# A change to a kernel

A Trainium2 kernel in raw Bass. Each change is traced through the code before it is run; then its result is given, and at the end why.

## The inputs

From the reference program:

~~~python
D_MODEL = 2048
BATCH = 1
SEQ = 256
DEPTH = 1
N_MIXERS = 2
N_A_LAYERS = (DEPTH + N_MIXERS - 1) // N_MIXERS
N_B_LAYERS = DEPTH // N_MIXERS
HGRN_EXPAND = 128
HGRN_HEADS = D_MODEL // HGRN_EXPAND
HGRN_KEY_DIM = HGRN_HEADS * HGRN_EXPAND
HGRN_HEAD_V = D_MODEL // HGRN_HEADS
CHUNK = 64
CONV_WIDTH = 3
FFN_DIM = 5632
EPS = 1e-6
HEAD_DIM = 128
SB_HEADS = D_MODEL // (2 * HEAD_DIM)
GDN_HEADS = D_MODEL // (2 * HEAD_DIM)
SB_WIDTH = SB_HEADS * HEAD_DIM
GDN_WIDTH = GDN_HEADS * HEAD_DIM
D_MIX = SB_WIDTH + GDN_WIDTH
N_IN = 3 * SB_WIDTH + 4 * GDN_WIDTH + 2 * GDN_HEADS
SB_BLOCK = 128
SHORT_CONV = 4
N_MEM = 256
X_HEADS = 4
X_HEAD_DIM = 128
X_WIDTH = X_HEADS * X_HEAD_DIM
D_FF = (11 * D_MODEL) // 4
FFN_CONV = 3
_drawn_inputs = setup_inputs
def setup_inputs(seed=0):
    out = dict(first_inputs(seed))
    for name, value in second_inputs(seed + 1).items():
        if name != "x":
            out[name + "_2"] = value
    return out
def setup_inputs(seed=0):
    import zlib
    import numpy as np
    out = dict(_drawn_inputs(seed))
    spreads = {}
    factors = {'hgrn_gnorm': 3.05,
     'norm_post_mix': 3.175,
     'norm_pre_ffn': 3.008,
     'norm_post_ffn': 4.327,
     'mix_norm_2': 5.502,
     'gdn_norm_2': 8.0,
     'xattn_norm_2': 8.0,
     'mem_norm_2': 8.0,
     'ffn_norm_2': 6.218,
     'ffn_conv_bias_2': 6.364,
     'final_norm_2': 2.807}
    for name, (base, spread) in spreads.items():
        noise = np.random.default_rng([zlib.crc32(name.encode()), seed]).standard_normal(out[name].shape)
        drawn = base * np.exp(spread * noise) if base else spread * noise
        out[name] = __import__('jax').numpy.asarray(drawn.astype(out[name].dtype))
    for name, factor in factors.items():
        out[name] = (out[name] * factor).astype(out[name].dtype)
    return out
~~~

## The kernel

This version passes the check below. Parts that the changes do not touch are left out, as marked.

~~~python
from contextlib import ExitStack
import numpy as np
import concourse.bass as bass
from concourse import mybir
F32 = mybir.dt.float32
F32R = mybir.dt.float32r
U8 = mybir.dt.uint8
ALU = mybir.AluOpType
ACT = mybir.ActivationFunctionType
AXX = mybir.AxisListType.X
P = 128
T = 256
D = 2048
DT = D // P
F = 5632
FT = F // P
EPS = 1e-6
HEADS = 16
SLOTS = 4
# ... lines 20 to 22 left out
VEC_PARTS = [("pre_mix", DT), ("post_mix", DT), ("pre_ffn", DT), ("post_ffn", DT), ("mix", DT),
# ... lines 24 to 26 left out
VEC_AT, VEC_N = {}, 0
# ... lines 28 to 38 left out
BLOCK_AT, GROUP_AT, _b, _g = {}, {}, 0, 0
for _name, _n in STREAM:
    BLOCK_AT[_name], GROUP_AT[_name] = _b, _g
# ... lines 42 to 44 left out
WIDE_AT = {"hgout": 0, "down1": 8, "mixout": 12, "xo": 20, "down2": 24}
NORMS = ("n1", "n2", "n3", "n4", "n5", "n8", "n10", "n12")
class Steps:
    def __init__(self, sem, names):
        self.sem, self.names, self.n = sem, names, len(names)
    def count(self, name, turn=0):
        return self.n * turn + self.names.index(name) + 2
# ... lines 52 to 55 left out
        self.sem, self.names = sem, names
    def count(self, name):
        return self.names.index(name) + 1
# ... lines 59 to 61 left out
def pause(n):
    for _ in range(n):
        yield
# ... lines 65 to 71 left out
def build(nc, xT, memT, stream, tail, vecs, gates, consts, masks, outT):
    ctx = ExitStack()
    with ctx:
        def sb(name, shape, dt=F32, stack=None):
            return (stack or ctx).enter_context(nc.sbuf_tensor(name, shape, dt))
        def sem(name):
            return ctx.enter_context(nc.semaphore(name))
# ... lines 79 to 86 left out
        rr = sb("rr", [P, T])
        lnr = sb("lnr", [P, T])
        sst = sb("sst", [P, len(NORMS), 4, 2])
        ss2 = sb("ss2", [P, len(NORMS), 2, 2])
        rc = sb("rc", [P, len(NORMS), 2])
# ... lines 92 to 97 left out
        mt = m[:].rearrange("p (f c n) t -> p f c (n t)", f=4, c=2)
        grow = memr[:, DT // 2:].rearrange("p a t -> p (a t)")
# ... lines 100 to 168 left out
        acc = ctx.enter_context(nc.psum_tensor("acc", [P, 4, 512], F32))
        ps = ctx.enter_context(nc.psum_tensor("ps", [P, 4, 512], F32))
        raw_in = [sem(f"raw_in{b}") for b in range(SLOTS)]
# ... lines 172 to 175 left out
        evac = sem("evac")
        chunk_done = sem("chunk_done")
        chunk_out = sem("chunk_out")
# ... lines 179 to 181 left out
        row_in, grow_in = sem("row_in"), sem("grow_in")
        nA, nV, nP = [], [], []
        nA += [f"n7_sq{c}" for c in range(4)] + ["n7_ln", "n7_r"] + [f"n7_hi{c}" for c in range(4)]
        nP += ["n7_ssq"]
        nV += [f"n7_{w}" for w in ("add0", "add1", "add2", "h0", "h1", "h2", "lo0", "h3", "lo1", "lo2", "lo3")]
        norm_act = Steps(sem("norm_act"), nA)
# ... lines 188 to 205 stand in the diff
        NA = {n: Marks(sem(f"act_{n}"), names(t)) for n, t in act_names.items()}
        NV = {n: Marks(sem(f"vec_{n}"), names(t)) for n, t in vec_names.items()}
        NP = {n: Marks(sem(f"pe_{n}"), names(t)) for n, t in pe_names.items()}
        hg_act = Steps(sem("hg_act"), names("ad ao"))
# ... lines 210 to 213 left out
        hg_vec = Steps(sem("hg_vec"), names(
            "q k qb qf ks w1 lo1 up1 c0 w2 lo2 up2 c1 w3 lo3 up3 c2 w4 lo4 up4 c3 w5 "
            "lo5 up5 c4 w6 lo6 up6 c5 lo7 up7 c6"))
        hg_vec_out = Steps(sem("hg_vec_out"), names("og os hi lo"))
        hg_pe = Steps(sem("hg_pe"), names("diag g0 g1 g2 g3 g4 g5 g6 l128"))
# ... lines 219 to 225 left out
        sb_act = Steps(sem("sb_act"), names("abs e l w hi"))
        sb_vec = Steps(sem("sb_vec"), names("zm sp w lo"))
# ... lines 228 to 236 left out
        gd_vec_out = Steps(sem("gd_vec_out"), names("og os hi lo"))
# ... lines 238 to 249 left out
        def at(lap, k):
# ... lines 251 to 256 left out
        def take_lo(dve, lap, k):
            r, b = at(lap, k)
            dve.wait_ge(hi_ready, SLOTS * r + b + 1)
            nc.vector.tensor_tensor(wlo[:, b, :], raw[:, b, :], whi[:, b, :].bitcast(F32),
                                    ALU.subtract).then_inc(lo_ready, 1)
# ... lines 262 to 267 left out
        def evacuate(dve, dest, group, par, wide):
            dve.wait_ge(half_out, group - wide + 1)
            nc.vector.tensor_tensor(dest, acc[:, 2 * par:2 * par + 2, 0:T], half[:, par],
                                    ALU.add).then_inc(evac, 1)
        def sum_halves(dve, group, par, wide, plain):
            dve.wait_ge(half_out, group - wide + 1)
            nc.vector.tensor_tensor(half[:, par], acc[:, 2 * par:2 * par + 2, 0:T], half[:, par],
                                    ALU.add).then_inc(summed, 1)
            dve.wait_ge(summed, group - wide - plain + 1)
        def evacuate_scaled(dve, dest, group, par, wide, plain, norm):
            sum_halves(dve, group, par, wide, plain)
            dve.wait_ge(NA[norm].sem, NA[norm].count("rr"))
            nc.vector.tensor_tensor(dest, half[:, par], rr[:].unsqueeze(1).broadcast_to([P, 2, T]),
                                    ALU.mult).then_inc(evac, 1)
        def by_token(ap):
            return ap.rearrange("p c (h d) -> p c h d", h=2)
        def evacuate_tokens(dve, dest, group, par, wide, norm):
            sum_halves(dve, group, par, wide, 0)
            dve.wait_ge(NA[norm].sem, NA[norm].count("r"))
            scale = factor(norm)
            nc.vector.tensor_tensor(dest, by_token(half[:, par]),
                                    scale.unsqueeze(2).unsqueeze(3).broadcast_to([P, 2, 2, P]),
                                    ALU.mult).then_inc(evac, 1)
        def factor(s, c=None):
            return rc[:, NORMS.index(s)] if c is None else rc[:, NORMS.index(s), c:c + 1]
        def weigh_tokens(c, b, q, src, kt, par, start, stop):
            w = slice(q * 256, (q + 1) * 256)
            nc.tensor.matmul(acc[:, 2 * par + c, :].rearrange("p (s n) -> p s n", s=2),
                             src[:, kt, c * P:(c + 1) * P], wts[:, :, b, w], start=start, stop=False)
            return nc.tensor.matmul(acc[:, 2 * par + c, 0:T], src[:, kt, T + c * P:T + (c + 1) * P],
                                    whi[:, b, w], start=False, stop=stop)
        def multiply(pe, lap, k, group, par, src, kb, first, last, side=None, norm=None,
                     tokens=False):
            r, b = at(lap, k)
            if kb == first:
# ... lines 303 to 308 stand in the diff
            for n in range(2):
# ... lines 310 to 315 stand in the diff
                    c = q * 256 + n * P
                    nc.tensor.matmul(acc[:, 2 * par + n, :], whi[:, b, c:c + P], src[:, kt, :],
                                     start=start, stop=False)
                    mm = nc.tensor.matmul(acc[:, 2 * par + n, 0:T], wlo[:, b, c:c + P],
                                          src[:, kt, 0:T], start=False, stop=stop)
# ... lines 321 to 324 left out
        def weigh_wide(pe, lap, k, group, par, src, kts, start, stop, marks, side):
            r, b = at(lap, k)
            pe.wait_ge(lo_ready, SLOTS * r + b + 2 + SLOTS)
            if start:
                pe.wait_ge(evac, group + 1)
# ... lines 330 to 345 left out
        def wide_done(eng, lap, k, name, grp, c):
            if c == 0:
                eng.wait_ge(chunk_done, WIDE_AT[name] + grp + 1)
            else:
                r, b = at(lap, k)
                eng.wait_ge(blk_used, SLOTS * r + b + 1 + SLOTS)
        def wide_product(eng, what, name, src, kbs, phase, mid, end, side=None, ready=None, held=False):
            lap = BLOCK_AT[name] // SLOTS
            first = 24 if phase else 0
            for f in range(4):
                grp = f + (4 if phase else 0)
                group = GROUP_AT[name] + grp
                for i in range(2 * len(kbs)):
                    k = first + 2 * len(kbs) * f + i
                    final = i == 2 * len(kbs) - 1
                    if what == "pe":
                        if i % 2 == 0:
                            kb = kbs[i // 2]
                            if ready is not None:
                                ready(eng, kb)
                            steps = side
                            if side is None:
                                steps = slots(4, mid(f)) if i == 0 and f else None
                            weigh_wide(eng, lap, k, group, group % 2, src, range(4 * kb, 4 * kb + 4),
                                       i == 0, i + 2 == 2 * len(kbs), True, steps)
                        continue
# ... lines 372 to 382 stand in the diff
                    if lap * SLOTS + k + AHEAD < N_BLOCKS:
# ... lines 384 to 404 stand in the diff
            if f:
                last = {"n1": f"sq{2 * f + c - 2}", "n4": f"sq{f - 1}{c}"}
                act.wait_ge(NA[s].sem, NA[s].count(last.get(s, f"sq{f - 1}")))
# ... lines 408 to 422 stand in the diff
            n = NORMS.index(s)
# ... lines 424 to 435 stand in the diff
                ins = nc.scalar.activation(lnr[:, c * P:(c + 1) * P], ident, ACT.Copy, scale=factor(s, c))
            ins.then_inc(NA[s].sem, 1)
        def broadcast(pe, s, bank):
            pe.wait_ge(NA[s].sem, NA[s].count("dg"))
# ... lines 440 to 443 left out
        def row_factor(act, s, bank):
            act.wait_ge(NP[s].sem, NP[s].count("b"))
            nc.scalar.activation(rr[:], ps[:, bank, 0:T], ACT.Copy).then_inc(NA[s].sem, 1)
        def feature_rows(kt):
            return ps[:, kt // 2 % 4, kt % 2 * T:(kt % 2 + 1) * T]
        def turn_tensor(pe, s, f, ready):
            if f >= 2:
                if s == "n12":
                    pe.wait_ge(NA[s].sem, NA[s].count(f"hi{f - 2}"))
                else:
                    pe.wait_ge(NV[s].sem, NV[s].count(f"lo{f - 2}"))
            for c in range(2):
                ready(pe, f, c)
                for j in range(4):
                    mm = nc.tensor.transpose(feature_rows(4 * f + j)[:, c * P:(c + 1) * P],
                                             x[:, f, c, j * P:(j + 1) * P], ident)
            mm.then_inc(NP[s].sem, 1)
        def turn_scalar(act, s, f, gain, dest):
            act.wait_ge(NP[s].sem, NP[s].count(f"t{f}"))
# ... lines 463 to 478 stand in the diff
                if c == 0:
                    pe.wait_ge(chunk_out, WIDE_AT[name] + grp + 1)
                else:
                    pe.wait_ge(evac, GROUP_AT[name] + grp + 3)
            return ready
        def renewed(s):
            return lambda pe, f, c: pe.wait_ge(NV[s].sem, NV[s].count(f"x{f}{c}"))
        def follow_tensor(pe, s, name):
            def mid(f):
                yield
                turn_tensor(pe, s, f - 1, added(name))
# ... lines 490 to 501 left out
        def tail_tensor(pe, s, name):
# ... lines 503 to 505 left out
            pe.wait_ge(NV[s].sem, NV[s].count("lo2"))
            broadcast(pe, s, 0)
            yield
        def tail_scalar(act, s, gain):
            turn_scalar(act, s, 3, gain, hs)
# ... lines 511 to 514 left out
            row_factor(act, s, 0)
            yield
        def tail_vector(dve, s, gain):
            total(dve, s)
# ... lines 519 to 573 stand in the diff
            dve.wait_ge(NA[post].sem, NA[post].count("r"))
            if post == "n2":
                dve.wait_ge(NV[post].sem, NV[post].count(f"g{f}"))
            else:
                dve.wait_ge(evac, GROUP_AT["down1"] + f + 3)
            for c in range(2):
# ... lines 580 to 629 stand in the diff
            for t in range(4 * f, 4 * f + 4):
                g = VEC_AT["pre_mix"] + t
                ins = nc.scalar.activation(hs[:, t, 0:T], xf[:, t, :], ACT.Copy, scale=vec[:, g:g + 1])
            ins.then_inc(NA["n1"].sem, 1)
        def first_square(act, u):
            act.wait_ge(NV["n1"].sem, NV["n1"].count(f"xc{u}"))
            square(act, "n1", u // 2, u % 2, x[:, u // 2, u % 2]).then_inc(NA["n1"].sem, 1)
        def first_low(dve, f):
            dve.wait_ge(NA["n1"].sem, NA["n1"].count(f"hi{f}"))
            for t in range(4 * f, 4 * f + 4):
                ins = low_part(t, xf[:, t, :], "pre_mix")
            ins.then_inc(NV["n1"].sem, 1)
        def first_copy(dve, u):
            dve.wait_ge(NP["n1"].sem, NP["n1"].count(f"t{u}"))
            nc.vector.tensor_copy(x[:, u // 2, u % 2], ps[:, u % 4, :]).then_inc(NV["n1"].sem, 1)
        def first_turn(pe, u):
# ... lines 646 to 648 left out
            if u >= 4:
                pe.wait_ge(NV["n1"].sem, NV["n1"].count(f"xc{u - 4}"))
# ... lines 651 to 656 left out
            mm.then_inc(NP["n1"].sem, 1)
# ... lines 658 to 662 left out
            pe.wait_ge(NV["n1"].sem, NV["n1"].count("xc4"))
# ... lines 664 to 701 left out
        def memory_scalar(act):
# ... lines 703 to 710 left out
            nc.scalar.activation(lnr[:], ps[:, 2, 0:T], ACT.Ln, bias=EPS,
                                               scale=1.0 / D).then_inc(norm_act.sem, 1)
# ... lines 713 to 723 left out
            pe.wait_ge(gd_vec.sem, gd_vec.count("S", 3))
# ... lines 725 to 752 left out
        def product(eng, what, name, dest=None, src=None, side=None, norm=None):
            lap, g0 = BLOCK_AT[name] // SLOTS, GROUP_AT[name]
            for k in range(8):
                grp, kb = divmod(k, 4)
# ... lines 757 to 794 left out
        def whole_blocks(lv):
            fine = blockwise(lv - 1)
# ... lines 797 to 809 left out
        def hg_vector(dve, turn, par, last=False):
# ... lines 811 to 841 left out
        def hg_vector_out(dve, turn, par):
# ... lines 843 to 846 left out
            gain = vec[:, VEC_AT["hgrn_gain"]:VEC_AT["hgrn_gain"] + 1]
# ... lines 848 to 851 left out
            o2 = og.rearrange("p (h t) -> p h t", h=2)
            dst = os_[:, bass.ds(2 * turn, 2), :]
            nc.vector.tensor_scalar(dst[:, :, 0:T], o2, 1.0, None, ALU.mult).then_inc(hg_vec_out.sem, 1)
            dve.wait_ge(hg_vec_out.sem, hg_vec_out.count("hi", turn))
# ... lines 856 to 871 left out
        def hg_scalar(act, turn, par, last=False):
# ... lines 873 to 887 left out
        def hg_tensor(pe, turn, par, last=False):
# ... lines 889 to 933 left out
        def hg_stage(eng, what, turn_expr, par, side, norm=False):
            lap, g = BLOCK_AT["hg"] // SLOTS + 5 * turn_expr, GROUP_AT["hg"] + 5 * turn_expr
            for k in range(20):
                grp, kb = divmod(k, 4)
# ... lines 938 to 957 left out
        def hg_all(eng, what, take_in, attend, put_out):
# ... lines 959 to 971 left out
            if what == "pe":
                eng.wait_ge(hg_vec_out.sem, hg_vec_out.count("lo", 5))
                side = last_turn()
                wide_product(eng, what, "hgout", os_, range(3), 0, nothing, skip, side)
                drain(side)
                eng.wait_ge(hg_vec_out.sem, hg_vec_out.count("lo", 7))
                wide_product(eng, what, "hgout", os_, (3,), 1, nothing, skip)
            elif what == "act":
# ... lines 980 to 985 stand in the diff
                side = last_turn()
                wide_product(eng, what, "hgout", os_, range(3), 0, nothing, keep_first(eng), side)
                drain(side)
                mid, end = keep_second(eng)
                wide_product(eng, what, "hgout", os_, (3,), 1, mid, end, held=True)
        def gate_scalar(act):
            act.wait_ge(gate_in, 32)
            nc.scalar.activation(tls[:, 0], tl[:], ACT.Copy).then_inc(gt_act.sem, 1)
            nc.scalar.activation(ea[:], gaw[:, 0:8], ACT.Exp).then_inc(gt_act.sem, 1)
# ... lines 995 to 1002 left out
            nc.scalar.activation(gt2[:, 1], gt2[:, 1], ACT.Exp, scale=-1.0).then_inc(gt_act.sem, 1)
            act.wait_ge(gt_act.sem, gt_act.count("e"))
            nc.scalar.activation(gt2[:, 1], gt2[:, 1], ACT.Ln, bias=1.0).then_inc(gt_act.sem, 1)
            yield from pause(4)
            act.wait_ge(gt_vec.sem, gt_vec.count("cum"))
            nc.scalar.activation(gt2[:, 2], gt2[:, 3], ACT.Exp).then_inc(gt_act.sem, 1)
            act.wait_ge(gt_vec.sem, gt_vec.count("tot"))
            nc.scalar.activation(gt2[:, 4], gt2[:, 4], ACT.Exp).then_inc(gt_act.sem, 1)
        def gate_vector(dve):
# ... lines 1012 to 1016 left out
            dve.wait_ge(NA["n5"].sem, NA["n5"].count("r"))
            for c in range(2):
                ins = nc.vector.scalar_tensor_tensor(gt2[:, 0, c], lg[:, c, 8:16], factor("n5", c),
                                                     gaw[:, 8:16], ALU.mult, ALU.add)
# ... lines 1021 to 1038 left out
        def gate_tensor(pe):
            yield from pause(7)
            pe.wait_ge(gt_vec.sem, gt_vec.count("tll"))
            for c in range(2):
                yield from pause(2)
                o = ps[:, 2, 16 * c:16 * c + 16]
                for kt in range(DT):
                    hi = hs[:, kt, c * P:(c + 1) * P]
# ... lines 1047 to 1058 left out
        def mix_stage(eng, what, first, groups, dest, side):
            for k in range(4 * groups):
                grp, kb = divmod(k, 4)
# ... lines 1062 to 1086 left out
                pe.wait_ge(sb_vec.sem, sb_vec.count("lo", t - 1))
# ... lines 1088 to 1140 left out
            dve.wait_ge(sb_act.sem, sb_act.count("hi", t))
# ... lines 1142 to 1146 left out
        def gd_vector_in(dve, t, par):
            g = GROUP_AT["mix"] + 12 + 4 * t
            def taps(s, first):
                for j in (first, first + 1):
                    for h in range(2):
                        c = VEC_AT["gdn_conv"] + (s * 8 + 2 * t + h) * 4 + j
                        y, src = gy[:, s, h * T:(h + 1) * T], gin[:, par, s, h, j:j + T]
# ... lines 1154 to 1178 left out
                dve.wait_ge(sb_vec.sem, sb_vec.count("lo", 3))
# ... lines 1180 to 1240 left out
            dve.wait_ge(gd_pe.sem, gd_pe.count("S", t))
# ... lines 1242 to 1254 left out
        def gd_vector_out(dve, t, par):
            dve.wait_ge(gd_act_out.sem, gd_act_out.count("or", t))
            og, gain = o_out, vec[:, VEC_AT["gdn_gain"]:VEC_AT["gdn_gain"] + 1]
# ... lines 1258 to 1260 left out
            o2 = og.rearrange("p (h n) -> p h n", h=2)
# ... lines 1262 to 1265 left out
            dve.wait_ge(gd_vec_out.sem, gd_vec_out.count("hi", t))
# ... lines 1267 to 1275 left out
        def gd_scalar(act, t, par):
# ... lines 1277 to 1281 left out
            nc.scalar.activation(gr[:].rearrange("p (a b) -> p a b", a=2), ps[:, 0:2, :], ACT.Ln,
                                 bias=EPS).then_inc(gd_act.sem, 1)
            act.wait_ge(gd_act.sem, gd_act.count("ln", t))
# ... lines 1285 to 1291 left out
            for lv in range(1, LEVELS):
# ... lines 1293 to 1295 left out
                if lv == 1:
                    for h in range(2):
                        for c in range(2):
                            ins = nc.scalar.activation(vb[:, 2 * h + c, :], ps[:, 3, col(2 * h + c)], ACT.Copy,
                                                       scale=gts[:, c, 2 * t + h:2 * t + h + 1])
                    ins.then_inc(gd_act.sem, 1)
                    for h in range(2):
                        ins = nc.scalar.activation(kbe[:, h, :], ps[:, 2, col(2 * h + 1)], ACT.Copy,
                                                   scale=gt2[:, 5, 1, 2 * t + h:2 * t + h + 1])
                    ins.then_inc(gd_act.sem, 1)
                    for h in range(2):
                        ins = nc.scalar.activation(ktl[:, h, :], ps[:, 2, col(2 * h)], ACT.Copy,
                                                   scale=gt2[:, 4, 0, 2 * t + h:2 * t + h + 1])
# ... lines 1309 to 1312 left out
            nc.scalar.activation(nwT[:].rearrange(flat), ps[:, 1, 0:2 * P], ACT.Copy,
                                 scale=-1.0).then_inc(gd_act.sem, 1)
# ... lines 1315 to 1329 left out
                pe.wait_ge(sb_vec.sem, sb_vec.count("lo", 3))
# ... lines 1331 to 1384 left out
            pe.wait_ge(gd_vec.sem, gd_vec.count("S", t))
# ... lines 1386 to 1399 left out
        def mix_all(eng, what, opening, gates_, attend, take_in, delta, memory):
# ... lines 1401 to 1413 left out
            if what == "pe":
                eng.wait_ge(gd_vec_out.sem, gd_vec_out.count("lo", 1))
                wide_product(eng, what, "mixout", mixs, range(3), 0, nothing, skip, side)
                drain(side)
                eng.wait_ge(gd_vec_out.sem, gd_vec_out.count("lo", 3))
                wide_product(eng, what, "mixout", mixs, (3,), 1, follow_tensor(eng, "n8", "mixout"), skip)
# ... lines 1420 to 1425 stand in the diff
                wide_product(eng, what, "mixout", mixs, range(3), 0, nothing, onto(eng, "mixout"), side)
                drain(side)
                wide_product(eng, what, "mixout", mixs, (3,), 1, follow_vector(eng, "n8", "xattn"),
                             onto(eng, "mixout"))
        def cross_tensor(pe):
            def scores(p):
                pe.wait_ge(evac, GROUP_AT["xq"] + p + 3)
# ... lines 1433 to 1445 left out
            def outputs(p):
                pe.wait_ge(evac, GROUP_AT["xv"] + p + 3)
# ... lines 1448 to 1466 left out
        def cross_scalar(act):
            def exponents(p):
                act.wait_ge(xa_vec.sem, xa_vec.count(f"nmx{p}"))
                for a in range(4 * p, 4 * p + 4):
                    ins = nc.scalar.activation(pr[:, a, :], ps[:, a // 2, a % 2 * T:(a % 2 + 1) * T], ACT.Exp,
                                               bias=mx[:, a:a + 1], scale=float(P) ** -0.5,
# ... lines 1473 to 1527 left out
        def cross_out(pe, side):
            lap, g = BLOCK_AT["xo"] // SLOTS, GROUP_AT["xo"]
            pe.wait_ge(xa_vec.sem, xa_vec.count("lo0"))
# ... lines 1531 to 1534 left out
            pe.wait_ge(xa_vec.sem, xa_vec.count("lo1"))
            weigh_wide(pe, lap, 0, g, 0, xs, (2, 3), False, True, True, None)
            weigh_wide(pe, lap, 2, g + 1, 1, xs, (2, 3), False, True, True, None)
            turn_tensor(pe, "n10", 0, added("xo"))
            for f in (2, 3):
                mid = slots(4, follow_tensor(pe, "n10", "xo")(f))
                weigh_wide(pe, lap, 2 * f, g + f, f % 2, xs, range(4), True, True, True, mid)
        def mlp(eng, what, which, opening):
# ... lines 1543 to 1545 left out
            lap0, g0 = BLOCK_AT[name] // SLOTS, GROUP_AT[name]
# ... lines 1547 to 1550 left out
            def pass_(i, side):
                lap, g = lap0 + 2 * i, g0 + 2 * i
                for k in range(8):
                    part, kb = divmod(k, 4)
# ... lines 1555 to 1563 left out
                    elif what == "dve":
# ... lines 1565 to 1567 left out
                        if kb == 3:
# ... lines 1569 to 1574 left out
                            for tap in range(3):
                                for t in range(2):
                                    y, src = cy[:, 2 * part + t, :], cin[:, 2 * part + t, tap:tap + T]
# ... lines 1578 to 1587 left out
                    else:
                        multiply(eng, lap, k, g + part, part, hs, kb, 0, 3, side,
                                 norm=("n3", "n10")[which] if part == 0 else None)
# ... lines 1591 to 1597 left out
                    eng.wait_ge(va.sem, va.count("hi", i))
# ... lines 1599 to 1608 left out
                    pe.wait_ge(mlp_vec[which].sem, mlp_vec[which].count("lo", UP_GROUPS // 2 - back))
# ... lines 1610 to 1624 left out
        def _(sp):
            gains_end = VEC_AT["conv1"]
            def load(lap, b, source):
                sp.wait_ge(lo_ready, SLOTS * lap + b + 1)
                sp.dma_start(raw[:, b, :], stream[source]).then_inc(raw_in[b], 16)
            sp.dma_start(vec[:, 0:gains_end], vecs[:, 0:gains_end]).then_inc(const_in, 16)
# ... lines 1631 to 1633 left out
            for name, count in STREAM:
                lap = BLOCK_AT[name] // SLOTS
                if name in ("hg", "up1", "mix", "up2"):
                    first = 1 if name == "hg" else 0
                    with sp.Fori(first, count // SLOTS) as i:
                        for b in range(SLOTS):
                            load(i + lap, b, SLOTS * (i + lap) + b)
                else:
                    for p in range(count):
                        load(lap + p // SLOTS, p % SLOTS, stream_block(name, p))
            for q in range(8):
                sp.wait_ge(NV["n12"].sem, NV["n12"].count(f"o{q}"))
                sp.dma_start(outT[:, 2 * q:2 * q + 2, :], memr[:, 2 * q:2 * q + 2, :]).then_inc(out_done, 16)
            sp.wait_ge(out_done, 128)
        @block.scalar
# ... lines 1649 to 1654 stand in the diff
            first_high(act, 1)
            round_hi(act, 0, 1)
            first_square(act, 0)
            first_square(act, 1)
            first_high(act, 2)
            round_hi(act, 0, 2)
            first_square(act, 2)
            first_square(act, 3)
            first_high(act, 3)
# ... lines 1664 to 1669 stand in the diff
                    gd_scalar, memory_scalar)
# ... lines 1671 to 1679 stand in the diff
            diagonal(act, "n12")
            turn_scalar(act, "n12", 3, "final", memr)
        @block.vector
        def _(dve):
            for s in (norm_vec, hg_vec_in, hg_vec, hg_vec_out, *mlp_vec, gt_vec, sb_vec, gd_vec_in, gd_vec, gd_vec_out, xa_vec):
                dve.sem_inc(s.sem, 1)
            dve.sem_inc(lo_ready, SLOTS)
            dve.sem_inc(evac, 2)
            dve.wait_ge(const_in, 16)
            first_low(dve, 0)
            take_lo(dve, 0, 0)
# ... lines 1691 to 1715 left out
            dve.wait_ge(NP["n12"].sem, NP["n12"].count("b"))
            for q in range(8):
                dve.wait_ge(NA["n12"].sem, NA["n12"].count("hi3" if q >= 6 else "hi2"))
                nc.vector.tensor_tensor(memr[:, 2 * q:2 * q + 2, :], memr[:, 2 * q:2 * q + 2, :],
                                        ps[:, 0, 0:T].unsqueeze(1).broadcast_to([P, 2, T]),
                                        ALU.mult).then_inc(NV["n12"].sem, 1)
        @block.tensor
        def _(pe):
# ... lines 1724 to 1730 left out
            passage_tensor(pe, "n3")
            mlp(pe, "pe", 0, opening_tensor(pe, "n3"))
            wide_product(pe, "pe", "down1", acts, range(DOWN_BLOCKS), 0, nothing, skip, ready=down_ready(0))
            passage_tensor(pe, "n5")
# ... lines 1735 to 1744 left out
            turn_tensor(pe, "n12", 3, added("down2"))
            pe.wait_ge(NA["n12"].sem, NA["n12"].count("hi2"))
            broadcast(pe, "n12", 0)
        @block.gpsimd
        def _(pool):
# ... lines 1750 to 1755 left out
            pool.dma_start(vec[:, taps:VEC_N], vecs[:, taps:VEC_N]).then_inc(taps_in, 16)
# ... lines 1757 to 1759 left out
                    nc.gpsimd.tensor_copy(
                        KM[:, lv % 2].rearrange("p (n u h) -> p n u h", u=2, h=1 << lv),
                        keys(1 << lv)).then_inc(hg_pool.sem, 1)
            for k, (name, gain) in enumerate((("hgout", "post_mix"), ("down1", "post_ffn"))):
# ... lines 1764 to 1770 stand in the diff
            pool.dma_start(tl[:], tail).then_inc(gate_in, 16)
            pool.dma_start(gaw[:], gates).then_inc(gate_in, 16)
            pool.dma_start(neg[:], consts[:, 4 * P + 2 * T:4 * P + 2 * T + 384]).then_inc(neg_in, 16)
            for t in range(4):
                if t == 3:
                    pool.wait_ge(evac, GROUP_AT["mix"] + 27 + 3)
                    pool.dma_start(memr[:], memT).then_inc(mem_in, 16)
                for lv in range(1, LEVELS):
                    pool.wait_ge(gd_vec.sem, gd_vec.count(f"tt{lv - 1}", t))
                    if lv == 1 and t:
                        pool.wait_ge(gd_vec_out.sem, gd_vec_out.count("lo", t - 1))
                    elif lv > 1:
# ... lines 1783 to 1796 left out
def lay_out(i):
# ... lines 1798 to 1823 left out
    vecs = np.concatenate([parts[n].astype(f32, copy=False) for n, _ in VEC_PARTS], 1)
    assert vecs.shape[1] == VEC_N
    at = np.arange(P)
# ... lines 1827 to 1856 left out
~~~

## The check

Each version is built for the chip and then run in the instruction-level simulator with its race detector on. The run must end, and the outputs must be finite and agree with the reference within bounds. A version can fail by a data race, a semaphore race, a deadlock, NaN or inf, wrong values, a read of memory that it has not written, or a refusal by the build. The simulator fills memory that was never written with NaN and refuses most reads of bytes that still belong to an earlier tile. The race detector takes semaphore waits and drains, with what follows from them, as order. Queue order serves between TensorE's matmuls and transposes, except in the row-tile case below; on another engine it does not order a compute instruction's write after an earlier compute instruction's read, whatever the distance. It also counts as data races, when nothing orders them, two engines on one PSUM bank and 32-partition quadrant, reads included; two matmuls from different row tiles of one tiling mode into one bank and quadrant; and two Pool instructions in which different Q7 cores both read or both write the same 16 partitions, the cores being counted from each operand's start partition. A wait on an engine's compute instruction covers its earlier compute instructions. Most reads of SBUF or PSUM bytes last written under another tensor's name are refused, padding included.

## Change 1, to the kernel above

~~~diff
--- before.py
+++ after.py
@@ -188,18 +188,18 @@
         norm_vec = Steps(sem("norm_vec"), nV)
         norm_pe = Steps(sem("norm_pe"), nP)
         act_names = {
-            "n1": "hi0 hi1 sq0 sq1 hi2 sq2 sq3 hi3 sq4 sq5 sq6 sq7 ln r dg rr",
-            "n2": "sq0 sq1 sq2 sq3 ln r", "n4": "sq00 sq01 sq10 sq11 sq20 sq21 sq30 sq31 ln r",
-            "n3": "sq0 hi0 sq1 hi1 sq2 hi2 sq3 hi3 ln r dg rr", "n5": "sq0 hi0 sq1 hi1 sq2 hi2 sq3 hi3 ln r dg rr",
-            "n8": "sq0 hi0 sq1 hi1 sq2 hi2 sq3 hi3 ln r dg rr", "n10": "sq0 hi0 sq1 hi1 sq2 hi2 sq3 hi3 ln r dg rr",
-            "n12": "sq0 hi0 sq1 hi1 sq2 hi2 sq3 ln r dg hi3"}
+            "n1": "hi0 hi1 sq0 sq1 hi2 sq2 sq3 hi3 sq4 sq5 sq6 sq7 r dg rr",
+            "n2": "sq0 sq1 sq2 sq30 sq3 r", "n4": "sq00 sq01 sq10 sq11 sq20 sq21 sq30 sq31 r",
+            "n3": "h0 hi0 sq0 h1 hi1 sq1 h2 hi2 sq2 h3 hi3 sq3 r dg rr", "n5": "h0 hi0 sq0 h1 hi1 sq1 h2 hi2 sq2 h3 hi3 sq3 r dg rr",
+            "n8": "sq0 hi0 sq1 hi1 sq2 hi2 sq3 hi3 r dg rr", "n10": "sq0 hi0 sq1 hi1 sq2 hi2 sq3 hi3 r dg rr",
+            "n12": "sq0 hi0 sq1 hi1 sq2 hi2 sq3 r dg hi3"}
         vec_names = {
-            "n1": "lo0 lo1 xc0 xc1 lo2 xc2 xc3 lo3 xc4 xc5 xc6 xc7 s2 s1",
-            "n2": "g0 g1 g2 s2 s1 g3", "n4": "s2 s1",
-            "n3": "x00 x01 x10 x11 lo0 x20 x21 lo1 x30 x31 lo2 s2 s1 lo3",
-            "n5": "x00 x01 x10 x11 lo0 x20 x21 lo1 x30 x31 lo2 s2 s1 lo3",
-            "n8": "lo0 lo1 lo2 s2 s1 lo3", "n10": "lo0 lo1 lo2 s2 s1 lo3",
-            "n12": "s2 s1 o0 o1 o2 o3 o4 o5 o6 o7"}
+            "n1": "lo0 lo1 xc0 xc1 lo2 xc2 xc3 lo3 xc4 xc5 xc6 xc7 s2 s1 rc",
+            "n2": "g0 g1 g2 g30 s2 s1 rc g3", "n4": "s2 s1 rc",
+            "n3": "x00 x01 x10 x11 l00 l01 l02 lo0 x20 x21 l10 l11 l12 lo1 x30 x31 l20 l21 l22 lo2 l30 l31 l32 lo3 s2 s1 rc",
+            "n5": "x00 x01 x10 x11 l00 l01 l02 lo0 x20 x21 l10 l11 l12 lo1 x30 x31 l20 l21 l22 lo2 l30 l31 l32 lo3 s2 s1 rc",
+            "n8": "lo0 lo1 lo2 s2 s1 rc lo3", "n10": "lo0 lo1 lo2 s2 s1 rc lo3",
+            "n12": "s2 s1 rc o0 o1 o2 o3 o4 o5 o6 o7"}
         pe_names = {
             "n1": "t0 t1 t2 t3 t4 t5 t6 t7 b", "n3": "t0 t1 t2 t3 b", "n5": "t0 t1 t2 t3 b",
             "n8": "t0 t1 t2 t3 b", "n10": "t0 t1 t2 t3 b", "n12": "t0 t1 t2 t3 b"}
@@ -303,6 +303,8 @@
                 pe.wait_ge(evac, group + 1)
             if norm == "n7":
                 pe.wait_ge(norm_vec.sem, norm_vec.count(f"n7_lo{kb}"))
+            elif norm in ("n3", "n5"):
+                pe.wait_ge(NV[norm].sem, NV[norm].count(f"l{kb}0"))
             elif norm is not None:
                 pe.wait_ge(NV[norm].sem, NV[norm].count(f"lo{kb}"))
             pe.wait_ge(lo_ready, SLOTS * r + b + 1 + SLOTS)
@@ -310,6 +312,8 @@
                 for q in range(4):
                     kt = 4 * kb + q
                     start, stop = kt == 4 * first, kt == 4 * last + 3
+                    if norm in ("n3", "n5") and n == 0 and q:
+                        pe.wait_ge(NV[norm].sem, NV[norm].count(f"l{kb}{q}" if q < 3 else f"lo{kb}"))
                     if tokens:
                         mm = weigh_tokens(n, b, q, src, kt, par, start, stop)
                         continue
@@ -372,11 +376,12 @@
                     if i == 1 and f and side is None:
                         drain(mid(f))
                     ahead = round_hi if what == "act" else take_lo
-                    if final and what == "dve":
-                        end(f, lap, k, grp)
+                    late = final and what == "act" and name != "down1" and not (held and f == 3)
+                    if final:
+                        end(f, lap, k, grp, 0)
+                        if not late:
+                            end(f, lap, k, grp, 1)
                     if held and final and f == 3:
-                        if what == "act":
-                            end(f, lap, k, grp)
                         continue
                     if i % 2 and side is not None:
                         next(side, None)
@@ -384,21 +389,20 @@
                         ahead(eng, lap, k + AHEAD)
                     if i % 2 == 0 and side is not None:
                         next(side, None)
-                    if final and what == "act":
-                        end(f, lap, k, grp)
+                    if late:
+                        end(f, lap, k, grp, 1)
         def nothing(f):
             yield
-        def skip(f, lap, k, grp):
+        def skip(f, lap, k, grp, c):
             pass
         def onto(dve, name):
-            def end(f, lap, k, grp):
+            def end(f, lap, k, grp, c):
                 par = (GROUP_AT[name] + grp) % 2
-                for c in range(2):
-                    wide_done(dve, lap, k, name, grp, c)
-                    if grp >= 4:
-                        dve.wait_ge(evac, GROUP_AT[name] + f + 3)
-                    nc.vector.tensor_tensor(x[:, f, c], x[:, f, c], acc[:, 2 * par + c, :],
-                                            ALU.add).then_inc(evac if c else chunk_out, 1)
+                wide_done(dve, lap, k, name, grp, c)
+                if grp >= 4:
+                    dve.wait_ge(evac, GROUP_AT[name] + f + 3)
+                nc.vector.tensor_tensor(x[:, f, c], x[:, f, c], acc[:, 2 * par + c, :],
+                                        ALU.add).then_inc(evac if c else chunk_out, 1)
             return end
         def square(act, s, f, c, src):
             n = NORMS.index(s)
@@ -408,15 +412,15 @@
             return nc.scalar.activation(half[:, c].rearrange("p a t -> p (a t)"), src, ACT.Square,
                                         accum_out=sst[:, n, f, c:c + 1])
         def square_sums(act, s, name, src):
-            def end(f, lap, k, grp):
-                for c in range(2):
-                    if c == 0:
-                        act.wait_ge(chunk_out, WIDE_AT[name] + grp + 1)
-                    else:
-                        act.wait_ge(evac, GROUP_AT[name] + grp + 3)
-                    ins = square(act, s, f, c, src[:, f, c])
-                ins.then_inc(NA[s].sem, 1)
-                if s == "n2" and f == 3:
+            def end(f, lap, k, grp, c):
+                if c == 0:
+                    act.wait_ge(chunk_out, WIDE_AT[name] + grp + 1)
+                else:
+                    act.wait_ge(evac, GROUP_AT[name] + grp + 3)
+                ins = square(act, s, f, c, src[:, f, c])
+                if c == 1 or s == "n2" and f == 3:
+                    ins.then_inc(NA[s].sem, 1)
+                if c == 1 and s == "n2" and f == 3:
                     root(act, s)
             return end
         def total(dve, s, last="sq3"):
@@ -424,12 +428,13 @@
             dve.wait_ge(NA[s].sem, NA[s].count(last))
             nc.vector.tensor_tensor(ss2[:, n], sst[:, n, 0:2], sst[:, n, 2:4], ALU.add).then_inc(NV[s].sem, 1)
             dve.wait_ge(NV[s].sem, NV[s].count("s2"))
-            nc.vector.tensor_tensor(rc[:, n], ss2[:, n, 0], ss2[:, n, 1], ALU.add).then_inc(NV[s].sem, 1)
+            nc.vector.scalar_tensor_tensor(rc[:, n], ss2[:, n, 0], D * EPS, ss2[:, n, 1], ALU.add,
+                                           ALU.add).then_inc(NV[s].sem, 1)
+            dve.wait_ge(NV[s].sem, NV[s].count("s1"))
+            nc.vector.reciprocal(rc[:, n], rc[:, n]).then_inc(NV[s].sem, 1)
         def root(act, s):
-            act.wait_ge(NV[s].sem, NV[s].count("s1"))
-            nc.scalar.activation(factor(s), factor(s), ACT.Ln, bias=EPS, scale=1.0 / D).then_inc(NA[s].sem, 1)
-            act.wait_ge(NA[s].sem, NA[s].count("ln"))
-            nc.scalar.activation(factor(s), factor(s), ACT.Exp, scale=-0.5).then_inc(NA[s].sem, 1)
+            act.wait_ge(NV[s].sem, NV[s].count("rc"))
+            nc.scalar.activation(factor(s), factor(s), ACT.Sqrt, scale=float(D)).then_inc(NA[s].sem, 1)
         def diagonal(act, s):
             act.wait_ge(NA[s].sem, NA[s].count("r"))
             for c in range(2):
@@ -463,16 +468,20 @@
             for kt in range(4 * f, 4 * f + 4):
                 g = VEC_AT[gain] + kt
                 ins = nc.scalar.activation(dest[:, kt, 0:T], feature_rows(kt), ACT.Copy, scale=vec[:, g:g + 1])
-            ins.then_inc(NA[s].sem, 1)
+                if kt % 4 == 3 or kt % 4 == 1 and s in ("n3", "n5"):
+                    ins.then_inc(NA[s].sem, 1)
         def low_part(t, src, gain):
             g = VEC_AT[gain] + t
             return nc.vector.scalar_tensor_tensor(hs[:, t, T:2 * T], src, vec[:, g:g + 1],
                                                   hs[:, t, 0:T].bitcast(F32), ALU.mult, ALU.subtract)
         def turn_vector(dve, s, f, gain):
-            dve.wait_ge(NA[s].sem, NA[s].count(f"hi{f}"))
+            fine = s in ("n3", "n5")
             for kt in range(4 * f, 4 * f + 4):
+                if kt % 2 == 0:
+                    dve.wait_ge(NA[s].sem, NA[s].count(f"h{f}" if fine and kt % 4 == 0 else f"hi{f}"))
                 ins = low_part(kt, feature_rows(kt), gain)
-            ins.then_inc(NV[s].sem, 1)
+                if fine or kt % 4 == 3:
+                    ins.then_inc(NV[s].sem, 1)
         def added(name):
             def ready(pe, f, c):
                 grp = f + (4 if name == "mixout" else 0)
@@ -519,55 +528,51 @@
             turn_vector(dve, s, 3, gain)
             yield
         def gains(f):
-            return grow.rearrange("p (k t) -> p t k", t=DT)[:, 4 * f:4 * f + 4, :]
-        def by_tile(ap):
-            return ap.rearrange("p (t k) -> p t k", t=4)
+            return grow[:, 4 * f * P:4 * (f + 1) * P]
         def keep_first(dve):
-            def end(f, lap, k, grp):
+            def end(f, lap, k, grp, c):
                 par = (GROUP_AT["hgout"] + grp) % 2
-                for c in range(2):
-                    wide_done(dve, lap, k, "hgout", grp, c)
-                    nc.vector.tensor_copy(mt[:, f, c], acc[:, 2 * par + c, :]).then_inc(evac if c else chunk_out, 1)
+                wide_done(dve, lap, k, "hgout", grp, c)
+                nc.vector.tensor_copy(mt[:, f, c], acc[:, 2 * par + c, :]).then_inc(evac if c else chunk_out, 1)
             return end
-        def weigh_gain(dve, f):
+        def weigh_gain(dve, f, c):
             dve.wait_ge(grow_in, 1)
-            dve.wait_ge(NA["n2"].sem, NA["n2"].count(f"sq{f}"))
-            for c in range(2):
-                ins = nc.vector.tensor_tensor(by_tile(mt[:, f, c]), by_tile(mt[:, f, c]), gains(f), ALU.mult)
-            ins.then_inc(NV["n2"].sem, 1)
+            dve.wait_ge(NA["n2"].sem, NA["n2"].count("sq30" if f == 3 and c == 0 else f"sq{f}"))
+            ins = nc.vector.tensor_tensor(mt[:, f, c], mt[:, f, c], gains(f), ALU.mult)
+            if c or f == 3:
+                ins.then_inc(NV["n2"].sem, 1)
         def keep_second(dve):
             def mid(f):
-                weigh_gain(dve, f - 1)
+                for c in range(2):
+                    weigh_gain(dve, f - 1, c)
                 yield
-            def end(f, lap, k, grp):
+            def end(f, lap, k, grp, c):
                 par = (GROUP_AT["hgout"] + grp) % 2
-                for c in range(2):
-                    wide_done(dve, lap, k, "hgout", grp, c)
-                    dve.wait_ge(evac, GROUP_AT["hgout"] + f + 3)
-                    nc.vector.tensor_tensor(mt[:, f, c], mt[:, f, c], acc[:, 2 * par + c, :],
-                                            ALU.add).then_inc(evac if c else chunk_out, 1)
-                if f == 3:
+                wide_done(dve, lap, k, "hgout", grp, c)
+                dve.wait_ge(evac, GROUP_AT["hgout"] + f + 3)
+                nc.vector.tensor_tensor(mt[:, f, c], mt[:, f, c], acc[:, 2 * par + c, :],
+                                        ALU.add).then_inc(evac if c else chunk_out, 1)
+                if c == 1 and f == 3:
+                    weigh_gain(dve, 3, 0)
                     total(dve, "n2")
+                    weigh_gain(dve, 3, 1)
             return mid, end
         def keep_weighed(dve):
-            def end(f, lap, k, grp):
+            def end(f, lap, k, grp, c):
                 par = (GROUP_AT["down1"] + grp) % 2
                 dve.wait_ge(grow_in, 2)
-                for c in range(2):
-                    wide_done(dve, lap, k, "down1", grp, c)
-                    dve.wait_ge(NA["n4"].sem, NA["n4"].count(f"sq{f}{c}"))
-                    if c and f == 3:
-                        total(dve, "n4", "sq31")
-                    nc.vector.tensor_tensor(by_tile(mt[:, f, c]), by_tile(acc[:, 2 * par + c, :]), gains(f),
-                                            ALU.mult).then_inc(evac if c else chunk_out, 1)
+                wide_done(dve, lap, k, "down1", grp, c)
+                dve.wait_ge(NA["n4"].sem, NA["n4"].count(f"sq{f}{c}"))
+                if c and f == 3:
+                    total(dve, "n4", "sq31")
+                nc.vector.tensor_tensor(mt[:, f, c], acc[:, 2 * par + c, :], gains(f), ALU.mult).then_inc(evac if c else chunk_out, 1)
             return end
         def square_product(act):
-            def end(f, lap, k, grp):
+            def end(f, lap, k, grp, c):
                 par = (GROUP_AT["down1"] + grp) % 2
-                for c in range(2):
-                    wide_done(act, lap, k, "down1", grp, c)
-                    square(act, "n4", f, c, acc[:, 2 * par + c, :]).then_inc(NA["n4"].sem, 1)
-                if f == 3:
+                wide_done(act, lap, k, "down1", grp, c)
+                square(act, "n4", f, c, acc[:, 2 * par + c, :]).then_inc(NA["n4"].sem, 1)
+                if c == 1 and f == 3:
                     root(act, "n4")
             return end
         def renew(dve, s, post, f):
@@ -580,50 +585,46 @@
                 nc.vector.scalar_tensor_tensor(x[:, f, c], mt[:, f, c], factor(post, c), x[:, f, c],
                                                ALU.mult, ALU.add).then_inc(NV[s].sem, 1)
         def passage_tensor(pe, s):
-            for f in range(2):
+            turn_tensor(pe, s, 0, renewed(s))
+        def opening_tensor(pe, s):
+            for f in range(1, 4):
                 turn_tensor(pe, s, f, renewed(s))
-        def opening_tensor(pe, s):
-            yield
-            turn_tensor(pe, s, 2, renewed(s))
-            yield from pause(2)
-            turn_tensor(pe, s, 3, renewed(s))
-            yield from pause(4)
+                yield from pause(2)
+            yield
             pe.wait_ge(NV[s].sem, NV[s].count("lo2"))
             broadcast(pe, s, 0)
             yield
         def refresh_scalar(act, s, f, gain):
-            for c in range(2):
-                act.wait_ge(NV[s].sem, NV[s].count(f"x{f}{c}"))
-                ins = square(act, s, f, c, x[:, f, c])
-            ins.then_inc(NA[s].sem, 1)
+            act.wait_ge(NV[s].sem, NV[s].count(f"x{f}0"))
+            square(act, s, f, 0, x[:, f, 0])
             turn_scalar(act, s, f, gain, hs)
+            act.wait_ge(NV[s].sem, NV[s].count(f"x{f}1"))
+            square(act, s, f, 1, x[:, f, 1]).then_inc(NA[s].sem, 1)
         def passage_scalar(act, s, name, gain):
             round_hi(act, BLOCK_AT[name] // SLOTS, 2)
             for f in range(2):
                 refresh_scalar(act, s, f, gain)
         def opening_scalar(act, s, gain):
-            for f in (2, 3):
-                refresh_scalar(act, s, f, gain)
-            yield
+            refresh_scalar(act, s, 2, gain)
+            yield
+            refresh_scalar(act, s, 3, gain)
             root(act, s)
             diagonal(act, s)
             yield from pause(2)
             row_factor(act, s, 0)
             yield
         def passage_vector(dve, s, post, name, gain):
-            if post == "n2":
-                weigh_gain(dve, 3)
             renew(dve, s, post, 0)
             renew(dve, s, post, 1)
-            take_lo(dve, BLOCK_AT[name] // SLOTS, 2)
             turn_vector(dve, s, 0, gain)
             renew(dve, s, post, 2)
             turn_vector(dve, s, 1, gain)
-        def opening_vector(dve, s, post, gain):
+            take_lo(dve, BLOCK_AT[name] // SLOTS, 2)
             renew(dve, s, post, 3)
             turn_vector(dve, s, 2, gain)
+        def opening_vector(dve, s, post, gain):
+            turn_vector(dve, s, 3, gain)
             total(dve, s)
-            turn_vector(dve, s, 3, gain)
             yield
         def first_high(act, f):
             act.wait_ge(x_in[f], 16)
@@ -980,6 +981,7 @@
                 side = last_turn()
                 wide_product(eng, what, "hgout", os_, range(3), 0, nothing, skip, side)
                 drain(side)
+                nc.scalar.preload_act_table(ACT.Sqrt)
                 wide_product(eng, what, "hgout", os_, (3,), 1, nothing, square_sums(eng, "n2", "hgout", mt),
                              held=True)
             else:
@@ -1420,6 +1422,7 @@
             elif what == "act":
                 wide_product(eng, what, "mixout", mixs, range(3), 0, nothing, skip, side)
                 drain(side)
+                nc.scalar.preload_act_table(ACT.Sqrt)
                 wide_product(eng, what, "mixout", mixs, (3,), 1, follow_scalar(eng, "n8", "xattn", hs),
                              square_sums(eng, "n8", "mixout", x))
             else:
@@ -1649,6 +1652,7 @@
         def _(act):
             for s in (norm_act, hg_act_in, hg_act, hg_act_out, *mlp_act, gt_act, sb_act, gd_act_in, gd_act, gd_act_out, xa_act):
                 act.sem_inc(s.sem, 1)
+            nc.scalar.preload_act_table(ACT.Sqrt)
             act.wait_ge(const_in, 16)
             first_high(act, 0)
             round_hi(act, 0, 0)
@@ -1664,6 +1668,7 @@
             hg_all(act, "act", hg_scalar_in, hg_scalar, hg_scalar_out)
             passage_scalar(act, "n3", "up1", "pre_ffn")
             mlp(act, "act", 0, opening_scalar(act, "n3", "pre_ffn"))
+            nc.scalar.preload_act_table(ACT.Sqrt)
             wide_product(act, "act", "down1", acts, range(DOWN_BLOCKS), 0, nothing, square_product(act), held=True)
             passage_scalar(act, "n5", "mix", "mix")
             mix_all(act, "act", opening_scalar(act, "n5", "mix"), gate_scalar(act), sb_scalar, gd_scalar_in,
@@ -1671,9 +1676,11 @@
             product(act, "act", "xk", side=tail_scalar(act, "n8", "xattn"))
             product(act, "act", "xq")
             product(act, "act", "xv", side=cross_scalar(act))
+            nc.scalar.preload_act_table(ACT.Sqrt)
             wide_product(act, "act", "xo", xs, (0,), 0, follow_scalar(act, "n10", "ffn2", hs),
                          square_sums(act, "n10", "xo", x))
             mlp(act, "act", 1, tail_scalar(act, "n10", "ffn2"))
+            nc.scalar.preload_act_table(ACT.Sqrt)
             wide_product(act, "act", "down2", acts, range(DOWN_BLOCKS), 0,
                          follow_scalar(act, "n12", "final", memr), square_sums(act, "n12", "down2", x))
             root(act, "n12")
@@ -1764,7 +1771,9 @@
                 pool.wait_ge(evac, GROUP_AT[name] + 2)
                 g = VEC_AT[gain]
                 row = memr[0:1, 0:DT // 2, :].rearrange("p a t -> p (a t)")
-                pool.dma_start(row.rearrange("p (k t) -> p k t", t=DT), vecs[:, g:g + DT].unsqueeze(0)).then_inc(row_in, 16)
+                with nc.allow_non_contiguous_dma("one element of a gain at a time"):
+                    pool.dma_start(row.rearrange("p (t k) -> p t k", t=DT),
+                                   vecs[:, g:g + DT].rearrange("k t -> t k").unsqueeze(0)).then_inc(row_in, 16)
                 pool.wait_ge(row_in, 16 * k + 16)
                 nc.gpsimd.partition_broadcast(grow, row).then_inc(grow_in, 1)
             pool.wait_ge(evac, GROUP_AT["down1"] + 3 + 3)
~~~

### Trace

1. Hunks in order.
 - Names: "ln" goes, "rc" comes, "sq30" and "g30" appear, and n3/n5 gain h, l00..l32.
 - `multiply`: n3/n5 wait per feature tile.
 - `wide_product`: `end` takes c, and `late` splits the act calls.
 - `onto`, `square_sums`, `keep_*`, `square_product`: one c per call.
 - `total`/`root`: add, reciprocal, Sqrt on rc.
 - `turn_scalar`/`turn_vector`: finer increments on hs and ps.
 - `gains`, and the row DMA in memr: tile-major layout.
 - `weigh_gain`, `renew` callers, passages and openings: reordered.
 - Table preloads for Sqrt on the Scalar queue.

2. Do the n3 marks match issue order on act? `refresh_scalar` squares c=0 with no increment. `turn_scalar` increments at kt%4==1 and 3, giving h{f}, hi{f}; the c=1 square then gives sq{f}. That is "h0 hi0 sq0 h1 hi1 sq1 ...", after which come r, dg, rr. They match. The c=0 accumulator is covered by sq{f}, a later instruction of the same engine.

3. Do the n3 marks match on Vector? The passage runs renew 0, renew 1, turn 0 (four increments), renew 2, turn 1, `take_lo`, renew 3, turn 2. The opening runs turn 3, total. The list is x00 x01 x10 x11 l00 l01 l02 lo0 x20 x21 l10.. lo1 x30 x31 l20.. lo2 l30.. lo3 s2 s1 rc, 27 marks. Each place agrees.

4. n2: `square_sums` increments for both c at f=3, giving sq0 sq1 sq2 sq30 sq3 r. On Vector, mids 1..3 give g0..g2 (only c=1 increments). At f=3, c=1 the order is `weigh_gain(3,0)` = g30, total = s2 s1 rc, `weigh_gain(3,1)` = g3. This equals the list. Can the in-place multiply of mt[:,3,0] overtake the square that reads it? It waits for "sq30", which itself followed `chunk_out` from the Vector add. The c=1 half waits for "sq3". `renew` f=3 waits for "g3", covering g30 too.

5. Arithmetic of the norm: rc = (ss2[0] + D*EPS) + ss2[1], then the reciprocal, then Sqrt with `scale=float(D)`: sqrt(D/(S + D·EPS)) = 1/sqrt(S/D + EPS). This is the old factor. The reciprocal waits for "s1", the root for "rc", and each norm has its own rc slot. The Trainium skill's ScalarE page measures sqrt at 58 ULP at most on [1,2), harmless here. It also lists the cheap functions as filler in every set, so Copy and Square do not need another table.

6. Gain layout: row is [1,2048], viewed (t k) with t=16, k=128, filled from vecs[k, g+t]. So row[128t+k] holds feature tile t, partition k. `gains(f)` takes columns 512f..512f+511, tiles 4f..4f+3. mt[:, f, c] is 512 features in (t k) order, as the removed `by_tile` split said. Same pairing. The DMA has 2048 one-element runs, spread on t=16, 128 per engine, under the allowance block; row is fully written before `partition_broadcast`, which waits for `row_in`.

7. PSUM banks in the fine split: could act and Vector meet in one bank? feature_rows uses bank kt//2%4: for f=0, kt 0,1 are bank 0 and kt 2,3 bank 1. Vector starts kt 0 after h0, when act is done with bank 0; it starts kt 2 after hi0. f=1 uses banks 2,3. PE's f=2 transposes into banks 0,1 wait for lo0, f=3 for lo1, and `broadcast` into bank 0 waits for lo2. Every reuse is held.

8. `multiply` for n3/n5: kb waits for l{kb}0, then q=1,2 for l{kb}1, l{kb}2 and q=3 for lo{kb}, all in n=0, before the tokens branch. The low write of tile kt follows the high write through h/hi, so both halves of hs[:, kt] are complete. n=1 comes later on the same queue, and its tiles are already covered.

9. Is there a deadlock in the reordered opening? PE now turns only f=0 ahead, then f=1, 2, 3 at the first, third and fifth step of its side generator. The lines that step the generator, 321 to 324, are left out. If a block takes two steps (one per n), f=1 is issued during kb=0, f=2 during kb=1, f=3 during kb=2. Each precedes the wait of the block that needs it. The old generator gave turn 3 at its fourth step, so one step after each block would have stalled at kb=3 already; two steps fit. Old and new bodies both yield eight times, so `broadcast` comes at the same step relative to later generators.

10. Vector against that: turn 1 waits for h1, which needs t1, which PE issues once kb=0's first half is queued; kb=0 needs lo0 and block 0's low part, both earlier. `take_lo(...,2)` now stands after turn 1; only kb=2 needs it, while turn 2's transposes come during kb=1. Turn 2 waits for h2 from act's first opening step, which needs x2 and t2, both available. Turn 3 waits for t3, issued in kb=2; kb=2 needs lo2 and block 2, both in the passage. Root then needs rc from the first Vector opening step. No cycle shows.

11. Does act stall by reaching `refresh_scalar(3)` only on its second step? Between steps it can only run `round_hi` for blocks shortly ahead, whose slots are freed by PE blocks that the Vector passage feeds. It need not wait for a block whose slot is tied to kb=3 first, unless the second step were four blocks away. Hidden lines 1555 to 1563 step it; nothing printed suggests such a gap.

12. `wide_product` ordering: act's end(f,0) now comes before `round_hi(k + AHEAD)`. It waits for `chunk_out`, which Vector issues after `chunk_done` of this group; PE needs only blocks before k + AHEAD for that. Not circular. On down1 both act ends precede `round_hi`: c=1 waits for `blk_used` of block k, and `keep_weighed` waits for sq{f}{c}, while total before the c=1 multiply waits for sq31. It drains. With held and f=3, late is False, both ends run, then the continue as before.

13. half under the squares: each f>0 waits for sq{f-1} (for n4, the same c; for n1, sq{2f+c-2}). For n3 at f=0 the earlier squares were met by total, then by root's "rc" wait, so the overwrite is ordered.

14. Preloads: each is a bare Scalar instruction touching no tensor. Lines that might still name "ln" for one of the eight norms stand outside the print; `norm_act`'s n7 keeps its own "ln".

15. Weighing: no race, wrong count or bad operand was found. The riskiest new access is the early read of a ps bank by Vector after h{f}, closed by the kt//2 bank split and the second wait for hi{f}. What stays open is the unseen stepping rate of the PE side generator, which would give a hang. Forecast: the version should pass.

Verdict before the run: it passes the check (chance of passing: 80 in 100).

### Result

The version passed the check. It also gave the right result on a Trainium2 chip.

## Why change 1 passed

A near version failed with a data race:

~~~text
PsumBankConflict: PSUM bank conflict (core 0): DVE READ(ps) and the earlier Activation READ(ps) both use PSUM bank 4, partitions 0-31, and nothing orders them: the earlier instruction is Activation instruction #324 and engine DVE is only synchronized with Activation instructions through #323.
Prior Instruction I-1693 : ACT Activation out=[dt.float32r@hs_set+512:[[8192, 128], [1, 256]]] in=[dt.float32@ps_set+256:[[2048, 128], [1, 256]], 0, dt.float32@vec_set+33:[[978, 128], [1, 1]], 0] func=ActivationFunctionType.Copy  update:S[act_n3]++1
[cut]
~~~

From that version to this one:

~~~diff
--- before.py
+++ after.py
@@ -191,5 +191,5 @@
             "n1": "hi0 hi1 sq0 sq1 hi2 sq2 sq3 hi3 sq4 sq5 sq6 sq7 r dg rr",
             "n2": "sq0 sq1 sq2 sq30 sq3 r", "n4": "sq00 sq01 sq10 sq11 sq20 sq21 sq30 sq31 r",
-            "n3": "h00 h01 h02 hi0 sq0 h10 h11 h12 hi1 sq1 h20 h21 h22 hi2 sq2 h30 h31 h32 hi3 sq3 r dg rr", "n5": "h00 h01 h02 hi0 sq0 h10 h11 h12 hi1 sq1 h20 h21 h22 hi2 sq2 h30 h31 h32 hi3 sq3 r dg rr",
+            "n3": "h0 hi0 sq0 h1 hi1 sq1 h2 hi2 sq2 h3 hi3 sq3 r dg rr", "n5": "h0 hi0 sq0 h1 hi1 sq1 h2 hi2 sq2 h3 hi3 sq3 r dg rr",
             "n8": "sq0 hi0 sq1 hi1 sq2 hi2 sq3 hi3 r dg rr", "n10": "sq0 hi0 sq1 hi1 sq2 hi2 sq3 hi3 r dg rr",
             "n12": "sq0 hi0 sq1 hi1 sq2 hi2 sq3 r dg hi3"}
@@ -469,5 +469,5 @@
                 g = VEC_AT[gain] + kt
                 ins = nc.scalar.activation(dest[:, kt, 0:T], feature_rows(kt), ACT.Copy, scale=vec[:, g:g + 1])
-                if s in ("n3", "n5") or kt % 4 == 3:
+                if kt % 4 == 3 or kt % 4 == 1 and s in ("n3", "n5"):
                     ins.then_inc(NA[s].sem, 1)
         def low_part(t, src, gain):
@@ -478,8 +478,6 @@
             fine = s in ("n3", "n5")
             for kt in range(4 * f, 4 * f + 4):
-                if fine and kt % 4 < 3:
-                    dve.wait_ge(NA[s].sem, NA[s].count(f"h{f}{kt % 4}"))
-                elif fine or kt % 4 == 0:
-                    dve.wait_ge(NA[s].sem, NA[s].count(f"hi{f}"))
+                if kt % 2 == 0:
+                    dve.wait_ge(NA[s].sem, NA[s].count(f"h{f}" if fine and kt % 4 == 0 else f"hi{f}"))
                 ins = low_part(kt, feature_rows(kt), gain)
                 if fine or kt % 4 == 3:
~~~

The easiest break is Scalar and Vector meeting in one bank of `ps` while a group of four transposed tiles is read. `feature_rows(kt)` returns `ps[:, kt // 2 % 4, ...]`, so two neighbouring tiles share a bank: kt 0 and 1, then kt 2 and 3.

This version increments only after the second tile of each pair: `if kt % 4 == 3 or kt % 4 == 1 and s in ("n3", "n5")`. `turn_vector` waits at even kt, for `h{f}` and then `hi{f}`. When Vector enters a bank, Scalar has therefore read both its halves.

The near version incremented after every tile and waited for `h{f}{kt % 4}`. Vector could read the first tile of a pair while Scalar still read the second. The message shows this: an Activation Copy from `ps_set+256`, the second half of a bank, updating `act_n3`, is instruction #324, while DVE is synchronized only through #323. The DVE instruction is not named; it is likely `low_part` of the pair's first tile.

The rule is in the message, in the check's text and on the PSUM page, which says that two engines on one bank and quadrant collide, reads against reads included.

The trace in hindsight. The forecast was right. Step 7 decided it: the pairing by `kt//2%4`, and `h0`, `hi0` each ending a bank.

Step 6 holds: both access patterns lead with a dimension of size 1, so t, of size 16, is the slowest non-size-1 dimension, and 2048 runs over 16 engines are 128 each. The completion descriptor that the DMA page counts comes on top of those runs.

Step 5 goes further than the ScalarE page for Square: the page names relu, copy, identity and abs as the filler of every set, and does not name Square there. The passing run shows no wrong values from it.

Steps 9 and 11 rested on left-out stepping lines ("If a block takes two steps"); the pass settles the doubt about a hang. Step 14 left unseen uses of "ln" open; the completed build and run settle that for this program.

To carry over. When a wait between two engines reading PSUM is made finer, map each tile to its bank and check that the increment follows the last access to that bank, reads included.
